# A change to a kernel

A Trainium2 kernel in raw Bass. Each change is traced through the code before it is run; then its result is given, and at the end why.

## The inputs

From the reference program:

~~~python
D_MODEL = 1024
BATCH = 1
SEQ = 256
DEPTH = 2
CTX_LEN = 256
GRID_W = 64
N_MOD = 6
RMS_EPS = 1e-6
NEG_INF = -1e30
D_POOL = D_MODEL // 2
POOL_WINDOWS = (2, 4, 8, 16)
D_POOL_GROUP = D_POOL // len(POOL_WINDOWS)
NA_HEAD_DIM = 64
D_NA = D_MODEL - D_POOL
NA_HEADS = D_NA // NA_HEAD_DIM
WIN_R = 8
WIN_C = 16
D_IN_EVEN = D_POOL + 3 * D_NA
RW_HEAD = 64
RW_HEADS = D_MODEL // RW_HEAD
DECAY_LORA = 64
AAA_LORA = 64
GATE_LORA = 128
GN_EPS = 64e-5
D_FF = 4 * D_MODEL
HEAD_DIM = 64
ROPE_DIM = HEAD_DIM // 4
ROPE_THETA = 500000.0
NORM_EPS = 1e-6
NEG_INF_2 = -1e30
FORCE_SCORE = 1e6
MOBA_HEADS = D_MODEL // (2 * HEAD_DIM)
MOBA_BLOCK = 256
MOBA_TOPK = 3
MOBA_QCHUNK = 32
DIFF_HEADS = D_MODEL // (4 * HEAD_DIM)
DIFF_VDIM = 2 * HEAD_DIM
DIFF_QCHUNK = 128
MOBA_W = MOBA_HEADS * HEAD_DIM
DIFF_QK_W = DIFF_HEADS * 2 * HEAD_DIM
DIFF_V_W = DIFF_HEADS * DIFF_VDIM
EVEN_IN = 3 * MOBA_W + 2 * DIFF_QK_W + DIFF_V_W
EVEN_MIX = MOBA_W + DIFF_V_W
NSA_GROUP = 4
CMP_BLOCK = 32
def setup_inputs(seed=0):
    out = dict(first_inputs(seed))
    for name, value in second_inputs(seed + 1).items():
        if name != "x":
            out[name + "_2"] = value
    return out
def setup_inputs(seed=0):
    import zlib
    import numpy as np
    out = dict(_drawn_inputs(seed))
    spreads = {}
    factors = {'ev_rpb': 8.0,
     'rw_w1': 8.0,
     'rw_w2': 8.0,
     'rw_a0': 3.521,
     'rw_a1': 4.479,
     'rw_a2': 4.112,
     'rw_kk': 3.099,
     'rw_lnb': 8.0,
     'norm1_g_2': 8.0,
     'norm2_g_2': 4.039,
     'final_g_2': 2.894,
     'ev_lambda_2': 8.0,
     'ev_subln_g_2': 8.0,
     'od_cmp_pos_2': 6.59,
     'od_cmp_b1_2': 8.0,
     'od_cmp_b2_2': 8.0,
     'moe_bg_2': 8.0,
     'moe_be_2': 8.0}
    for name, (base, spread) in spreads.items():
        noise = np.random.default_rng([zlib.crc32(name.encode()), seed]).standard_normal(out[name].shape)
        drawn = base * np.exp(spread * noise) if base else spread * noise
        out[name] = jnp.asarray(drawn.astype(out[name].dtype))
    for name, factor in factors.items():
        out[name] = (out[name] * factor).astype(out[name].dtype)
    return out
~~~

## The kernel

This version passes the check below. Parts that the changes do not touch are left out, as marked.

~~~python
import numpy as np
import concourse.bass as bass
from concourse import mybir
from contextlib import ExitStack
FP32 = mybir.dt.float32
FP32R = mybir.dt.float32r
INT32 = mybir.dt.int32
ALU = mybir.AluOpType
ACT = mybir.ActivationFunctionType
AX = mybir.AxisListType
P = 128
D = 1024
# ... lines 13 to 20 left out
CHUNK = 64
N_CHUNK = SEQ // CHUNK
PAIRS = KT
LEVELS = 6
# ... lines 25 to 155 left out
    taken = dict.fromkeys(g, 0)
# ... lines 157 to 205 left out
    row, col = t // GRID_W, t % GRID_W
# ... lines 207 to 216 left out
        self.at = {}
# ... lines 218 to 223 left out
        self.own = (None, 0)
        self.counter = None
        self.at_block = 0
        self.taken = {}
# ... lines 228 to 231 left out
    def step(self, *event, by=1, sem=None):
        s = sem or self.counter
        self.count[s] = self.count.get(s, 0) + by
        self.own = (s, self.count[s])
        if event:
            self.mark(*event)
        return self.semaphore(s), by
    def mark(self, *event):
        assert event not in self.events.at, event
        self.events.at[event] = self.own
    def wait_ge(self, name, value):
        if name is not None and self.reached.get(name, 0) < value:
            self.reached[name] = value
            self.eng.wait_ge(self.semaphore(name), value)
def bass_two_blocks(nc, weights, consts, params, small, bias, pool_inv, x_t, out_t, events):
    ctx = ExitStack()
    with ctx:
# ... lines 249 to 253 left out
        def after(*event):
            if not events.known:
                return None, 0
            return events.known[event]
# ... lines 258 to 265 left out
        ps = ctx.enter_context(nc.psum_tensor("banks", [P, 8, 512], FP32))
        def cn(name, a=0, w=None, rows=slice(0, P)):
            at, width = CONST_COLS[name]
            return CN[rows, at + a:at + (a + w if w else width)]
        def pr(name, a=0, w=None, rows=slice(0, P)):
            at, width = PARAM_COLS[name]
            return PR[rows, at + a:at + (a + w if w else width)]
# ... lines 273 to 280 left out
        def psum(bank, a=0, w=512, rows=slice(0, P)):
            return ps[rows, bank, a:a + w]
# ... lines 283 to 288 left out
        SMALL = ARENA - 6144
# ... lines 290 to 339 left out
        def take_bank(pe, key, banks=None):
            pool = banks or bank_state["open"]
            b = pool[bank_state["next"] % len(pool)]
            bank_state["next"] += 1
            if bank_state["holder"][b] is not None:
                pe.wait_ge(*after("taken", *bank_state["holder"][b]))
            bank_state["holder"][b] = key
            events.where[key] = b
            return b
        def bank_of(key):
            return events.where_known.get(key, 0)
# ... lines 351 to 377 left out
        class Splits:
# ... lines 379 to 385 left out
            def high(self, act, i):
# ... lines 387 to 392 left out
                nc.scalar.activation(self.pair(j)[0], slot(j, 0, SLOT), ACT.Copy).then_inc(*act.step("high", j))
            def low(self, v, i):
# ... lines 395 to 408 left out
            def columns(self, pe, j, width, a, out, tiles, high, low, start=True, stop=True, check=False, norm=None, seg=None,
                        parts=None):
                terms = [(0, high, "h_high"), (1, high, None), (0, low, "h_low")]
                for n, (part, x, ready) in enumerate(terms):
                    for k in range(tiles):
                        if norm and ready:
                            pe.wait_ge(*after(ready, norm, k, *([] if seg is None else [seg])))
# ... lines 416 to 472 left out
        def mod_copied(q, m, first, last):
            q.wait_ge(*after("mod_moved", m, 2 * last - 1))
            nc.scalar.activation(COPIES[m, first], psum(7), ACT.Copy).then_inc(*q.step("mod_copied", m, first))
# ... lines 476 to 491 left out
        def fold_vector(v, *event):
            v.wait_ge(*after("consts"))
            nc.vector.tensor_reduce(FOLD, cn("ident").rearrange("p (g h) -> p h g", g=4)[:, 0:24], AX.X, ALU.add).then_inc(
                *v.step(*event))
        def second_windows_vector(v):
# ... lines 497 to 500 left out
            nc.vector.tensor_copy(Z[:, 22:].rearrange("p (k w) -> p k w", w=32)[:, :, 1:2],
                                  SC[:, 16:24].unsqueeze(2)).then_inc(*v.step("windows_c2"))
# ... lines 503 to 548 left out
        def silu_c(act):
# ... lines 550 to 552 left out
            nc.scalar.activation(Z[:, 22:].rearrange("p (k w) -> p k w", w=32)[:, :, 0:2],
                                 pr("c").rearrange("p (k s) -> p k s", s=2), ACT.Silu).then_inc(*act.step())
            nc.scalar.activation(SC[:, 0:16], pr("c"), ACT.Silu).then_inc(*act.step())
            nc.scalar.activation(SC[:, 16:24], pr("c2"), ACT.Silu).then_inc(*act.step("silu_c"))
# ... lines 557 to 602 left out
        def rms_scalar(act, key, src, segs, inputs, meanwhile=None):
# ... lines 604 to 616 left out
        def rms_vector(v, key, src, segs, inputs, meanwhile=None):
# ... lines 618 to 697 left out
        def x_sums_tensor(pe, key, segs, unread=0):
# ... lines 699 to 704 left out
        def root_scalar(act, key, seg, at=0):
# ... lines 706 to 712 left out
        def y_out_scalar(act, key, segs, then=None):
            act.stage("y_out")
            for g in range(KT):
# ... lines 716 to 721 left out
                nc.scalar.activation(y_place(segs)(g), src, ACT.Copy).then_inc(*act.step("taken", key, g))
                if then is not None:
                    then(g)
        def x_squares_scalar(act, key, xkey, seg, x=XT):
# ... lines 726 to 730 left out
        def scaled_vector(v, key, m, half, seg, x=XT):
# ... lines 732 to 773 left out
        def normed_residual_vector(v, key, m, half, seg, x=XT):
# ... lines 775 to 799 left out
        def project_tensor(pe, key, name, moving, ready, segs, stage="project", banks=None, then=None):
# ... lines 801 to 818 left out
        def sums_behind(pe, key, segs, meanwhile=None):
# ... lines 820 to 828 left out
        def y_sums(pe, key, segs, meanwhile=None):
# ... lines 830 to 883 left out
                        ins = nc.tensor.transpose(psum(b, i * P, P, slice(0, w)), S[:, u % A.slots, col:col + w], cn("ident"))
# ... lines 885 to 1008 left out
        def att_scalar(act, A, after_exp={}, after_turned={}):
# ... lines 1010 to 1020 left out
            def turned(u):
# ... lines 1022 to 1024 left out
                for n in range(0, len(blocks), 4):
# ... lines 1026 to 1032 left out
                    for i, m, w in runs:
                        nc.scalar.activation(T[0:w, u % 2, (n + i) * P:(n + i + m) * P],
                                             psum(b, i * P, m * P, slice(0, w)), ACT.Copy).then_inc(*act.step())
                    act.mark("taken", A.name, "turned", u, n // 4)
                act.mark(A.name, "T", u)
            def out(u):
                act.wait_ge(*after(A.name, "out", u))
                nc.scalar.activation(A.place(u), psum(bank_of((A.name, "out", u)), 0, P), ACT.Copy).then_inc(*act.step("taken", A.name, "out", u))
# ... lines 1041 to 1062 left out
        class Attention:
# ... lines 1064 to 1076 left out
            def ready(self, u):
# ... lines 1078 to 1082 left out
        def half(h):
            return slice(HD * (h % 2), HD * (h % 2) + HD)
        def head_of(u):
            return 2 * (u // 4) + u % 2, u // 2 % 2
        QA = area(FREE, 4, 512)
        KA = area(FREE + 2048, 4, 512)
# ... lines 1089 to 1108 left out
        def load_low_rank(g):
# ... lines 1110 to 1115 left out
            g.eng.dma_start(LOW["g2"], small[:, 5120:6144]).then_inc(*g.step("gate_w2", by=16, sem="gate_w2_loaded"))
# ... lines 1117 to 1148 left out
        def pool_scalar(act):
            act.stage("pooling")
            for gi in range(4):
                act.wait_ge(*after("pool", gi))
                b = bank_of(("pool", gi))
                nc.scalar.activation(CAT[:, :, gi, :], psum(b).rearrange("p (s t) -> p s t", t=SEQ), ACT.Copy,
                                     scale=pr("pool_scale", gi, 1)).then_inc(*act.step("taken", "pool", gi))
# ... lines 1156 to 1201 left out
        def ev_place(g):
            if g < 4:
                return UP[:, g, :, 16:272]
            dst = QA[:, g - 4] if g < 8 else KA[:, g - 8]
            return dst.rearrange("p (s t) -> p s t", t=SEQ)
        def ev_in_scalar(act):
            act.stage("project_ev_in")
            act.wait_ge(*after("pads"))
            for n in range(8):
                EV_IN.high(act, n + EV_IN.ahead)
                if n < 6:
                    for g in (2 * n, 2 * n + 1):
                        act.wait_ge(*after("ev_in", g))
                        nc.scalar.activation(ev_place(g), psum(bank_of(("ev_in", g))).rearrange("p (s t) -> p s t", t=SEQ),
                                             ACT.Copy).then_inc(*act.step("taken", "ev_in", g))
                else:
                    for seg in range(2):
                        act.wait_ge(*after("ev_v", n - 6, seg))
                        nc.scalar.activation(VA[:, 2 * seg:2 * seg + 2, (n - 6) * 256:(n - 5) * 256],
                                             psum(bank_of(("ev_v", n - 6, seg))).rearrange("p (t c) -> p t c", c=256),
                                             ACT.Copy).then_inc(*act.step("taken", "ev_v", n - 6, seg))
# ... lines 1223 to 1226 left out
        class LatentAttention(Attention):
# ... lines 1228 to 1231 left out
            def ready(self, u):
# ... lines 1233 to 1327 left out
        def mlp0_scalar(act):
            act.stage("mlp0")
            for n in range(32):
# ... lines 1331 to 1334 left out
                if r < 4:
# ... lines 1336 to 1344 left out
                    for f in tiles:
                        act.wait_ge(*after("squared", f))
                        nc.scalar.activation(H8_HI[:, f % 8], H8[:, f % 8], ACT.Copy).then_inc(*act.step("quarter_high", f))
                        act.mark("hidden_high", q, f % 8)
                elif q == 0:
                    for g in (2 * r - 8, 2 * r - 7):
                        act.wait_ge(*after("x02_part", q, g))
                        nc.scalar.activation(YT[:, :, g, :], two(psum(bank_of(("x02_part", q, g)))), ACT.Copy).then_inc(*act.step("taken", "x02_part", q, g))
# ... lines 1353 to 1409 left out
        def mlp_split_scalar(act):
            act.stage("mlp_up")
            for i in range(16):
# ... lines 1413 to 1421 left out
                for f in (2 * i, 2 * i + 1):
                    act.wait_ge(*after("relu2", f))
                    nc.scalar.activation(HID_HI[:, f], RELU2[:, f % 3], ACT.Copy).then_inc(*act.step("hidden_high", f))
            act.stage("mlp_down")
            def y_tile(g):
# ... lines 1427 to 1430 left out
                nc.scalar.activation(YT[:, X, g, :], src, ACT.Copy).then_inc(*act.step("taken", "x12_down", g))
# ... lines 1432 to 1451 left out
        RR = area(0, KT, SEQ)
# ... lines 1453 to 1455 left out
        KR = area(20992, KT, 512)
        VP = area(25088, 8, PAIRS, HD)
        HW, HA = area(29184, 8, 2, CHUNK), area(SMALL + 5120, 8, 2, CHUNK)
        GH = area(16384, SEQ)
        LOW = {n: area(SMALL + 1024 * i, D) for i, n in enumerate(("w1", "a1", "g1", "w2", "a2", "g2"))}
# ... lines 1461 to 1467 left out
        def wk_tile(g, low=False):
            j = block_of["wk"][g // 2]
            w = RING_LO[j % N_SLOTS][:, :] if low else slot(j, 0, SLOT)
            return w.rearrange("p (k i c) -> p k i c", i=2, c=P)[:, :, g % 2, :]
        def wk_high(act, tiles):
            for g in tiles:
# ... lines 1474 to 1476 left out
                nc.scalar.activation(WK_HI[g % 3], wk_tile(g), ACT.Copy).then_inc(*act.step("wk_high", g))
        def wk_low(v, tiles):
            for g in tiles:
                v.wait_ge(*after("wk_high", g))
                nc.vector.tensor_tensor(wk_tile(g, low=True), wk_tile(g), WK_HI[g % 3], ALU.subtract).then_inc(
                    *v.step("wk_low", g))
        def mix_k_high(act):
            for k in range(KT):
                act.wait_ge(*after("mix", "k", k))
                nc.scalar.activation(K_HI[:, :, k, :], MIX[1][:, :, k, :], ACT.Copy).then_inc(*act.step("mix_k_high", k))
# ... lines 1487 to 1491 left out
        def wk_tensor(pe):
# ... lines 1493 to 1498 left out
            def term(g, k, low_w, low_x):
                return nc.tensor.matmul(psum(bank_of(("wk", g))), wk_tile(g, low=True)[:, k, :] if low_w else WK_HI[g % 3][:, k, :],
# ... lines 1501 to 1535 left out
        def mixes_vector(v):
            v.stage("mixes")
            def mixed_tile(i, k):
                n, mu, segs = MIX_ORDER[i]
                sg = seg_of(segs)
                nc.vector.scalar_tensor_tensor(MIX[i % 2][:, sg, k, :], XX[:, sg, k, :],
                                               pr("mu", mu * KT + k, 1), HT[:, sg, k, :], ALU.mult, ALU.add).then_inc(*v.step("mix", n, k))
# ... lines 1543 to 1559 left out
            for i, (n, mu, segs) in enumerate(MIX_ORDER):
# ... lines 1561 to 1580 left out
                if n == "w":
                    for low, out in (([3], 1), ([4, 5], 3), ([6, 7], 5), ([], 7)):
                        wk_low(v, low)
# ... lines 1584 to 1597 left out
        def rw_out(q, name, tiles, copy):
            q.stage("project_" + name)
            for g in tiles:
                q.wait_ge(*after(name, g))
                w = SEQ if name == "wr" else 512
                dst = RR[:, g] if name == "wr" else KR[:, g]
                copy(dst, psum(bank_of((name, g)), 0, w)).then_inc(*q.step("taken", name, g))
                q.mark(name + "_out", g)
        def rwv_out(q, share, copy, then):
            for jj in range(4):
# ... lines 1608 to 1611 left out
                for late in range(2):
                    src = psum(b, 0, 512, half(late)).rearrange("p (t a o i) -> p t a o i", t=2, o=2, i=HD)
                    dst = VP[:, 4 * seg:4 * seg + 4].rearrange("p (t c) a i -> p t c a i", c=2)[:, :, late, 2 * jj:2 * jj + 2]
                    for odd in range(2):
                        copy(dst[half(odd)], src[:, :, :, odd, :]).then_inc(*q.step())
# ... lines 1617 to 1622 left out
        def heads_vector(v):
            v.wait_ge(*v.own)
            nc.vector.memset(HEADS, 0.0).then_inc(*v.step())
            nc.vector.tensor_reduce(HEAD_OF, cn("ident").rearrange("p (g h) -> p h g", g=4)[:, 0:16], AX.X, ALU.add).then_inc(
                *v.step())
            v.wait_ge(*v.own)
            nc.vector.tensor_copy(HEADS[:, 14:142].rearrange("p (g h) -> p g h", g=4)[:, :, 0:2],
                                  cn("heads", 14, 2).unsqueeze(1).to_broadcast([P, 4, 2])).then_inc(*v.step("heads"))
# ... lines 1631 to 1634 left out
        def spread_part(t, group, spread, roots):
            rows = slice(32 * group, 32 * group + 16)
            return spread[rows, t * P:(t + 1) * P], roots[rows]
        def spread_vector(v, spread):
            nc.vector.tensor_copy(spread.rearrange("p (a b) -> p a b", b=HD),
                                  HEAD_OF.unsqueeze(2).to_broadcast([P, 16, HD])).then_inc(*v.step())
        def features_tensor(pe):
# ... lines 1642 to 1671 left out
            def low_rank(n, w, mix, segs):
# ... lines 1673 to 1675 left out
                for k in range(KT):
                    pe.wait_ge(*after("mix", n, k))
                    ins = nc.tensor.matmul(psum(b, 0, len(segs) * SEQ), LOW[w][:, k * P:(k + 1) * P],
# ... lines 1679 to 1720 left out
        def features_scalar(act):
            def squares(tiles):
                for t in tiles:
                    act.wait_ge(*after("wk_out", t))
                    nc.scalar.activation(root_of(t), KR[:, t], ACT.Square, scale=pr("kk", t, 1)).then_inc(*act.step("kk_squares", t))
# ... lines 1726 to 1740 left out
            for n, fn, dst in (("w", ACT.Tanh, HW), ("a", ACT.Copy, HA)):
                act.wait_ge(*after("low_" + n))
                src = psum(bank_of(("low_" + n,))).rearrange("p (a b) -> p a b", b=CHUNK)
                nc.scalar.activation(dst[half(0), :, 0, :], src[half(0)], fn).then_inc(*act.step())
                for c in range(8):
                    nc.scalar.activation(dst[half(1), c, 1, :], src[half(1), place_of(c, 1)], fn).then_inc(*act.step())
# ... lines 1747 to 1768 left out
        def removal_key_vector(v, tiles):
            v.wait_ge(*after("low_g"))
            v.wait_ge(*v.own)
            for t in tiles:
                v.wait_ge(*after("kk_spread", t))
                nc.vector.scalar_tensor_tensor(KK[:, t], KR[:, t], pr("kk", t, 1), psum(bank_of(("kk_spread", t))),
                                               ALU.mult, ALU.mult).then_inc(*v.step("taken", "kk_spread", t))
        DECAY = float(np.exp(-0.5))
        at = 4096
        WK = {}
        for n, dims in (("B", (2, PAIRS, 64)), ("G", (2, PAIRS, 64)), ("AR", (2, PAIRS, 128)), ("BM", (2, PAIRS, 128)),
                        ("GM", (2, PAIRS, 128)), ("Y", (PAIRS, SEQ)), ("KS", (PAIRS, SEQ))):
# ... lines 1781 to 1783 left out
        at = 30208
        for n in ("E", "A", "L", "BN", "C", "S"):
            WK[n] = area(at, 2, PAIRS, 64)
# ... lines 1787 to 1793 left out
        for i, n in enumerate(("X", "XI", "Z", "U", "GN")):
            WK[n] = slots_area(1024 * i, 2, PAIRS, 64)
        AR_OF = [WK["AR"], slots_area(5120, 2, PAIRS, 128)]
        XI_OF = [WK["XI"], slots_area(7168, 2, PAIRS, 64)]
# ... lines 1798 to 1806 left out
        WORK_BANKS, INVERSE_BANKS = [0, 1, 2, 3, 4], [5, 6]
# ... lines 1808 to 1810 left out
            return 3 - c if c < 4 else 11 - c
        def flat(v):
            return v.rearrange("p a b -> p (a b)")
        def bank3(key, w=64):
            return psum(bank_of(key)).rearrange("p (a b) -> p a b", b=w)
        def pairs_matmul(pe, key, terms, width=64, pairs=range(PAIRS), ready=()):
            b = take_bank(pe, key, WORK_BANKS)
            for e in ready:
                pe.wait_ge(*after(*e))
            for n, p in enumerate(pairs):
                for h in range(2):
                    r = half(h)
                    ts = terms(p, r)
                    for i, (lhs, rhs) in enumerate(ts):
# ... lines 1825 to 1846 stand in the diff
            pe.stage("recurrence")
            pe.wait_ge(*after("taken", "low_a"))
            pe.wait_ge(*after("taken", "low_w"))
            def raws(c):
                for n, low, hid in (("w_raw", "w2", HW), ("a_raw", "a2", HA)):
                    for part in range(2):
# ... lines 1853 to 1860 stand in the diff
                AR = AR_OF[c % 2][:, d]
                for i, pairs in enumerate(order_parts(c)):
                    pairs_matmul(pe, (n, c, d, i), lambda p, r: [(x[r, p, :], AR[r, p, 0:w])], w, pairs,
                                 [(made, c, d), ("rho", c, d)])
            def seed(c, d):
                key, b = ("inverse_sum", c, d), INVERSE_BANKS[d]
                if bank_state["holder"][b] is not None:
                    pe.wait_ge(*after("taken", *bank_state["holder"][b]))
                bank_state["holder"][b] = key
                events.where[key] = b
                if c:
                    return
                pe.wait_ge(*after("inverse_t", c, d, 0))
                nc.tensor.matmul(psum(b), cn("ident"), flat(XI_OF[c % 2][:, d]), start=True, stop=True).then_inc(
                    *pe.step("seed", c, d))
            def grow(c, d, lv):
# ... lines 1877 to 1881 left out
                for p in range(PAIRS):
# ... lines 1883 to 1887 left out
            def value_turned(part):
                b = take_bank(pe, ("vt", part), WORK_BANKS)
                I = cn("ident64")
                for n in range(2):
                    p = 2 * part + n
                    for c in range(4):
                        for h in range(2):
                            ins = nc.tensor.matmul(psum(b, n * SEQ + c * 64, 64, half(h)), VP[half(h), 4 + c, p, :],
                                                   I[half(h), :], start=True, stop=True)
                ins.then_inc(*pe.step("vt", part))
            def bonus(part):
                b = take_bank(pe, ("bonus", part), WORK_BANKS)
# ... lines 1900 to 1903 left out
            def gate(part):
                b = take_bank(pe, ("gate", part), WORK_BANKS)
                pe.wait_ge(*after("taken", "low_g"))
                pe.wait_ge(*after("gate_w2"))
                for n in range(2):
                    t = 2 * part + n
                    ins = nc.tensor.matmul(psum(b, n * SEQ, SEQ), LOW["g2"][:, t * P:(t + 1) * P], GH, start=True, stop=True)
# ... lines 1911 to 1921 left out
            for c in range(8):
                main = c >= 4
                for lv in range(1, LEVELS):
                    for d in range(2):
                        X_, BM = WK["X"][:, d], bm_of(c, d)
                        pairs_matmul(pe, ("z", c, d, lv), lambda p, r: [(BM[r, p, 0:64], X_[r, p, :])],
                                     ready=[("bm_out", c, d), ("inverse", c, d, lv - 1)])
# ... lines 1929 to 1933 left out
                    if lv in (1, 4):
                        d = 0 if lv == 1 else 1
                        AR, GM, S, cc = AR_OF[c % 2][:, d], gm_of(c, d), WK["S"][:, d], place_of(c, d)
                        pairs_matmul(pe, ("w", c, d),
                                     lambda p, r: ([(AR[r, p, 0:64], S[r, p, :])] if c else [])
                                     + [(GM[r, p, 0:64], VP[r, cc, p, :])],
                                     ready=[("gm_out", c, d), ("wv_out", 0), ("wv_out", 1)]
# ... lines 1941 to 1944 left out
                    if lv in (2, 3) and c < 7:
                        d = lv - 2
                        pairs_turned(pe, ("bn", c, d), WK["B"][:, d])
                        pairs_turned(pe, ("gn", c, d), WK["G"][:, d])
# ... lines 1949 to 1954 left out
                for d in range(2):
                    XI, W = XI_OF[c % 2][:, d], WK["U"][:, d]
                    pairs_matmul(pe, ("u", c, d), lambda p, r: [(XI[r, p, :], W[r, p, :])],
                                 ready=[("w_out", c, d), ("inverse_t", c, d, LEVELS - 1)])
# ... lines 1959 to 1964 left out
                for d in range(2):
                    AR, BM, GM, S, U = AR_OF[c % 2][:, d], bm_of(c, d), gm_of(c, d), WK["S"][:, d], WK["Z"][:, d]
                    BN, GN, cc = WK["BN"][:, d], WK["GN"][:, d], place_of(c, d)
                    if c < 7:
                        pairs_matmul(pe, ("s", c, d),
                                     lambda p, r: [(BN[r, p, :], U[r, p, :]), (GN[r, p, :], VP[r, cc, p, :])],
                                     ready=[("u_out", c, d), ("bn_out", c, d), ("gn_out", c, d)])
                    if main:
                        pairs_matmul(pe, ("y", c, d), lambda p, r: [(S[r, p, :], AR[r, p, 64:128]),
                                                                    (U[r, p, :], BM[r, p, 64:128]),
                                                                    (VP[r, cc, p, :], GM[r, p, 64:128])],
                                     ready=[("u_out", c, d)])
                if c < 6:
                    raws(c + 2)
        def wkv_scalar(act, first):
            act.stage("recurrence")
            def sigmoids(c):
                load_table(act, ACT.Sigmoid)
                for d in range(2):
                    for n, buf in (("w_in", WK["L"][:, d]), ("a_in", WK["A"][:, d])):
                        act.wait_ge(*after(n, c))
                        nc.scalar.activation(flat(buf), flat(buf), ACT.Sigmoid).then_inc(*act.step(n + "_sig", c, d))
# ... lines 1987 to 1996 left out
            def system_out(n, dst, c, d):
                act.wait_ge(*after(n, c, d))
                nc.scalar.activation(WK[dst][:, d], bank3((n, c, d)), ACT.Copy).then_inc(*act.step("taken", n, c, d))
                act.mark(n + "_out", c, d)
            def seeded(c, d):
                act.wait_ge(*after("inverse_t", c, d, 0))
                act.wait_ge(*after("inverse_t", c - 1, d, LEVELS - 1))
                nc.scalar.activation(psum(INVERSE_BANKS[d]), flat(XI_OF[c % 2][:, d]), ACT.Copy).then_inc(
                    *act.step("seeded", c, d))
            def gate_out(part):
                act.wait_ge(*after("gate", part))
                act.wait_ge(*after("gamma", 7, 1))
                nc.scalar.activation(GATE[:, 2 * part:2 * part + 2], psum(bank_of(("gate", part))).rearrange(
                    "p (a b) -> p a b", b=SEQ), ACT.Copy).then_inc(*act.step("taken", "gate", part))
            def inverse_out(c, d, lv):
                act.wait_ge(*(after("inverse", c, d, lv) if lv < LEVELS - 1 else after("grown", c, d, lv)))
                nc.scalar.activation(flat(XI_OF[c % 2][:, d]), psum(INVERSE_BANKS[d]), ACT.Copy).then_inc(
# ... lines 2014 to 2020 left out
            for c in range(8):
# ... lines 2022 to 2025 left out
                for lv in range(1, LEVELS):
# ... lines 2027 to 2036 left out
                    if lv < 5 and not ahead:
# ... lines 2038 to 2040 left out
                        nc.scalar.activation(VT[:, 2 * part:2 * part + 2], psum(bank_of(("vt", part))).rearrange(
                            "p (a b) -> p a b", b=SEQ), ACT.Copy).then_inc(*act.step("taken", "vt", part))
                    if lv in (2, 3) and ahead:
                        d = lv - 2
                        turned_out(act, ("bn", c, d), WK["BN"][:, d])
                        act.mark("bn_out", c, d)
                        turned_out(act, ("gn", c, d), WK["GN"][:, d])
# ... lines 2048 to 2053 left out
                for d in range(2):
                    system_out("u", "Z", c, d)
                if not ahead:
                    for part in range(2, 4):
                        gate_out(part)
        def wkv_vector(v, part):
            v.stage("recurrence")
            mul, add, sub = ALU.mult, ALU.add, ALU.subtract
            tt, stt = nc.vector.tensor_tensor, nc.vector.scalar_tensor_tensor
            def over_steps(name, d=0):
                return pr(name, d * KT, KT).unsqueeze(2).to_broadcast([P, PAIRS, 64])
            def tokens(c, d):
                return slice(place_of(c, d) * CHUNK, place_of(c, d) * CHUNK + CHUNK)
            def x_tokens(c, d):
                return slice(tokens(c, d).start - SEQ, tokens(c, d).stop - SEQ)
            def raw_in(c):
                for n, buf, bias_name in (("w", WK["L"], "w0"), ("a", WK["A"], "a0")):
                    bias_ = pr(bias_name).rearrange("p (d a) -> p a d", d=2)
                    for part in range(2):
                        own = slice(4 * part, 4 * part + 4)
                        v.wait_ge(*after(n + "_raw", c, part))
                        tt(buf[:, :, own, :].rearrange("p d a i -> p a d i"),
                           psum(bank_of((n + "_raw", c, part))).rearrange("p (a d i) -> p a d i", d=2, i=CHUNK),
                           bias_[:, own, :].unsqueeze(3).to_broadcast([P, 4, 2, CHUNK]), add).then_inc(
                               *v.step("taken", n + "_raw", c, part))
                    v.mark(n + "_in", c)
            def running(c, d):
                E, L, C = (WK[n][:, d] for n in ("E", "L", "C"))
                v.wait_ge(*after("w_in_sig", c, d))
                nc.vector.tensor_tensor_scan(flat(C), cn("scan_keep"), flat(L), 0.0, mul, add).then_inc(*v.step())
                v.wait_ge(*v.own)
                if d == 0:
                    tt(E, C, L, sub).then_inc(*v.step())
                else:
                    tt(E, C[:, :, 63:64].to_broadcast([P, PAIRS, 64]), C, sub).then_inc(*v.step())
                    v.wait_ge(*v.own)
                    tt(C, E, L, add).then_inc(*v.step())
                v.mark("running", c, d)
            def erased(c, d):
                E, A, L, B = (WK[n][:, d] for n in ("E", "A", "L", "B"))
                AR, kk = AR_OF[c % 2][:, d], KK[:, :, tokens(c, d)]
                v.wait_ge(*after("before", c, d))
                tt(AR[:, :, 0:64], kk, E, mul).then_inc(*v.step("alpha", c, d))
# ... lines 2097 to 2103 stand in the diff
                stt(flat(B), flat(E), -1.0, flat(A), mul, mul).then_inc(*v.step("beta", c, d))
            def written(c, d):
                main = c >= 4
                E, A, L, C, G = (WK[n][:, d] for n in ("E", "A", "L", "C", "G"))
                AR, k = AR_OF[c % 2][:, d], KR[:, :, tokens(c, d)]
                if main:
                    v.wait_ge(*after("decay", c, d))
                    tt(AR[:, :, 64:128], RR[:, :, x_tokens(c, d)], C, mul).then_inc(*v.step())
                v.mark("rho", c, d)
                v.wait_ge(*v.own)
                stt(E, A, 1.0, over_steps("ka"), sub, mul).then_inc(*v.step())
# ... lines 2115 to 2121 stand in the diff
                    if c < 6:
                        nc.vector.tensor_copy(ks, E).then_inc(*v.step())
                    else:
                        tt(ks, ks, E, add).then_inc(*v.step())
                tt(G, E, L, mul).then_inc(*v.step("gamma", c, d))
            def state(c, d):
                main = c >= 4
                S = WK["S"][:, d]
                end = DEND[:, c % 2, d].unsqueeze(2).to_broadcast([P, PAIRS, 64])
                if main:
                    v.wait_ge(*after("y", c, d))
                    ys = WK["Y"][:, :, x_tokens(c, d)]
                    src = bank3(("y", c, d))
                    if c < 6:
                        nc.vector.tensor_copy(ys, src).then_inc(*v.step("taken", "y", c, d))
# ... lines 2137 to 2142 left out
                if c:
                    tt(S, S, bank3(("s", c, d)), add).then_inc(*v.step("taken", "s", c, d))
                    v.wait_ge(*v.own)
                    tt(S, S, end, mul).then_inc(*v.step("state", c, d))
                else:
                    tt(S, bank3(("s", c, d)), end, mul).then_inc(*v.step("taken", "s", c, d))
                    v.mark("state", c, d)
            def masked(name, c, d, dst):
                w = 128 if c >= 4 else 64
                for i, pairs in enumerate(order_parts(c)):
                    n = len(pairs)
                    mask = cn("order", d * 128, w).unsqueeze(1).to_broadcast([P, n, w])
                    v.wait_ge(*after(name, c, d, i))
                    src = psum(bank_of((name, c, d, i)), 0, n * w).rearrange("p (a b) -> p a b", b=w)
                    tt(dst[:, pairs[0]:pairs[0] + n, 0:w], src, mask, mul).then_inc(*v.step("taken", name, c, d, i))
                v.mark(name + "_out", c, d)
            def first_inverse(c, d):
                XI, bm = XI_OF[c % 2][:, d], bm_of(c, d)
                I = cn("ident64").unsqueeze(1).to_broadcast([P, PAIRS, 64])
                first = cn("first_level", 64 * (1 - d), 64).unsqueeze(1).to_broadcast([P, PAIRS, 64])
# ... lines 2163 to 2167 left out
                tt(XI, XI, I, add).then_inc(*v.step("inverse_t", c, d, 0))
# ... lines 2169 to 2198 left out
            for c in range(8):
                ahead = c < 7
                for lv in range(1, LEVELS):
                    for d in range(2):
                        mask = cn("later_levels", (d * 5 + lv - 1) * 64, 64).unsqueeze(1).to_broadcast([P, PAIRS, 64])
                        v.wait_ge(*after("z", c, d, lv))
                        tt(WK["Z"][:, d], bank3(("z", c, d, lv)), mask, mul).then_inc(*v.step("taken", "z", c, d, lv))
# ... lines 2206 to 2210 left out
                    if lv < 5 and not ahead:
                        for t in (2 * lv - 2, 2 * lv - 1):
                            stt(RKS[:, t], RR[:, t], pr("rk", t, 1), WK["KS"][:, t], mul, mul).then_inc(*v.step("rks", t))
# ... lines 2214 to 2228 left out
                if not ahead:
                    spread_vector(v, Y_SPREAD)
                    stt(CENTRE, cn("block_ones"), -1.0 / HD, cn("ident"), mul, add).then_inc(*v.step("centre"))
                    for t in range(KT):
                        v.wait_ge(*after("taken", "gate", t // 2))
                        stt(VT[:, t], VT[:, t], pr("lnb", t, 1), GATE[:, t], add, mul).then_inc(*v.step())
# ... lines 2235 to 2273 left out
        def readout_vector(v):
            v.stage("readout")
            stt, tt = nc.vector.scalar_tensor_tensor, nc.vector.tensor_tensor
            for t in range(KT):
                v.wait_ge(*after("yc_square", t // 2))
                stt(YL[:, t], psum(bank_of(("yc", t // 2)), (t % 2) * SEQ, SEQ), pr("lng", t, 1), GATE[:, t],
# ... lines 2280 to 2284 left out
            for part in range(4):
                two = slice(2 * part, 2 * part + 2)
# ... lines 2287 to 2295 left out
        def rope_tensor(pe, key, raw, g, ready):
            b = take_bank(pe, (key + "_rot", g))
            pe.wait_ge(*after(*ready))
            nc.tensor.matmul(psum(b, 0, SEQ), cn("swap"), raw, start=True, stop=True).then_inc(*pe.step(key + "_rot", g))
        def rope_pool(g_, key, g, raw, dst, ready):
            g_.wait_ge(*after(*ready))
            nc.gpsimd.tensor_tensor(dst, raw, cn("cos"), ALU.mult).then_inc(*g_.step(key + "_cos", g))
        def rope_vector(v, key, g, raw, dst):
# ... lines 2304 to 2307 left out
            nc.vector.tensor_tensor(dst, dst, raw, ALU.add).then_inc(*v.step(key + "_roped", g))
# ... lines 2309 to 2335 left out
        def ev2_scalar(act):
            act.stage("project_ev2")
            for i, (kind, n) in enumerate(E2_BLOCKS):
                EV2.high(act, i + EV2.ahead)
                if kind == "t":
                    for g in (2 * n, 2 * n + 1):
                        act.wait_ge(*after("e2", g))
                        nc.scalar.activation(RAW[:, g], psum(bank_of(("e2", g)), 0, SEQ), ACT.Copy).then_inc(*act.step("taken", "e2", g))
# ... lines 2344 to 2346 left out
                "p (a b) -> p a b", b=256), ACT.Copy).then_inc(*act.step("taken", "e2v", n))
# ... lines 2348 to 2357 left out
        def ev2_vector(v):
            v.stage("project_ev2")
            lp = pr("lam")
            nc.vector.tensor_tensor(LF[:, 0:1], lp[:, 0:1], lp[:, 1:2], ALU.mult).then_inc(*v.step())
            nc.vector.tensor_tensor(LF[:, 1:2], lp[:, 2:3], lp[:, 3:4], ALU.mult).then_inc(*v.step("lambda_products"))
            for i in range(len(E2_BLOCKS)):
                EV2.low(v, i + EV2.ahead)
# ... lines 2365 to 2373 left out
        def causal_pieces(n, col, dst, qt):
            full = [(n, col, dst, P, None)] if qt else []
            return full + [(n, col + qt * P, dst + qt * P, P, cn("causal"))]
        class CausalAttention(Attention):
# ... lines 2378 to 2381 left out
            def ready(self, u):
# ... lines 2383 to 2401 left out
        class DifferentialAttention(CausalAttention):
# ... lines 2403 to 2421 left out
            def values(self, u):
                h, qt = divmod(u, 2)
                return slice(0, P), [VV[:, i, 512 + h * P:512 + (h + 1) * P] for i in range(qt + 1)]
# ... lines 2425 to 2444 left out
        def subln_vector(v, h):
            if h == 0:
                nc.vector.tensor_scalar(LF[:, 10:11], pr("subln"), 1.0 - LAMBDA_INIT, None, ALU.mult).then_inc(*v.step())
# ... lines 2448 to 2456 left out
        PLACES_R = rounded("places", 18432, 2, WINDOWS * P)
# ... lines 2458 to 2465 left out
        at = 24064
# ... lines 2467 to 2508 left out
                    ins = nc.tensor.transpose(psum(turned[n], (k % 4) * P, P), tile, cn("ident"))
# ... lines 2510 to 2525 left out
            nc.tensor.matmul(psum(b, 0, 4), sort_const("earlier"), G[:, 0], start=True, stop=True)
            nc.tensor.matmul(psum(b, 4, 4), sort_const("earlier"), G[:, 1], start=True, stop=False)
# ... lines 2528 to 2578 left out
                    ins = nc.tensor.transpose(psum(b, h * P, P), AE[:, u % 3, h * P:(h + 1) * P], cn("ident"))
# ... lines 2580 to 2651 left out
        def moe_vector(v, l):
# ... lines 2653 to 2656 left out
            def step(ins):
                ins.then_inc(*v.step())
                v.wait_ge(*v.own)
            bias_ = pr("router_b", l * 20, 20)
            for t in range(2):
                v.wait_ge(*after("route", l, t))
                tt(R["logits"][:, t], psum(bank_of(("route", l, t)), 0, 20), bias_, ALU.add).then_inc(
# ... lines 2664 to 2680 left out
            step(nc.vector.tensor_reduce(R["own"], R["big"].rearrange("p t g e -> p t e g"), AX.X, ALU.add))
# ... lines 2682 to 2694 left out
            tt(R["at"], psum(b, 0, 8).rearrange("p (a b) -> p a b", b=4),
               R["starts"][:, 0:4].unsqueeze(1).to_broadcast([P, 2, 4]), ALU.add).then_inc(*v.step("taken", "counts", l))
# ... lines 2697 to 2701 left out
            def one_hot(a, n):
                slots = sort_const("slot").unsqueeze(1).unsqueeze(1).to_broadcast([P, 2, n, P])
                own = R["places"][:, :, a:a + n].unsqueeze(3).to_broadcast([P, 2, n, P])
                dst = PLACES_R[:, :, a * P:(a + n) * P].rearrange("p t (w s) -> p t w s", s=P)
# ... lines 2706 to 2789 left out
        def moe_scalar(act, l):
            act.stage(f"router{l}")
            R = ROUTE
            for n in (0, 2, 1, 3):
                t, c = n // 2, slice((n % 2) * 512, (n % 2) * 512 + 512)
                act.wait_ge(*after("h_t", l, n))
                nc.scalar.activation(TOK[0][:, t, c], psum(bank_of(("h_t", l, n))), ACT.Copy).then_inc(
                    *act.step("token_high", l, n))
            load_table(act, ACT.Exp)
            for k in range(0, KT, 2):
                act.wait_ge(*after("pair", l, k))
                nc.scalar.activation(XS[:, :, k, 0:SEQ], psum(bank_of(("pair", l, k))).rearrange("p (a b) -> p a b", b=SEQ),
                                     ACT.Copy).then_inc(*act.step("taken", "pair", l, k))
            MOE[l].high(act, 0)
            for k in range(KT):
                act.wait_ge(*after("rest", l, k, 0))
                nc.scalar.activation(XS[:, 0, k, SEQ:], psum(bank_of(("rest", l, k, 0)), 0, 3 * P), ACT.Copy).then_inc(
# ... lines 2807 to 2817 left out
            def slots_high(w):
# ... lines 2819 to 2821 left out
                for n, b in enumerate(y_banks(w)):
                    nc.scalar.activation(YS[0][:, w % 2, n * 512:n * 512 + 512], psum(b), ACT.Copy).then_inc(
                        *act.step("slots_y_high", l, w, n))
            for u in range(N_UNITS):
# ... lines 2826 to 2831 left out
                if u == 1:
                    for n in range(3):
                        act.wait_ge(*after("places_t", l, n))
                        m = min(2, WINDOWS - 2 * n)
                        nc.scalar.activation(PLACES_T[:, 2 * n:2 * n + m, :], psum(bank_of(("places_t", l, n)), 0, m * SEQ).rearrange(
                            "p (a b) -> p a b", b=SEQ), ACT.Copy).then_inc(*act.step("taken", "places_t", l, n))
# ... lines 2838 to 2845 left out
                nc.scalar.activation(AT_HI[:, u % 3], psum(b, 0, SEQ), ACT.Copy).then_inc(*act.step("hidden_t_high", l, u))
# ... lines 2847 to 2898 left out
        def od_scalar(act):
            act.stage("project_od")
            for b_, (kind, n) in enumerate(OD_BLOCKS):
# ... lines 2902 to 2907 left out
                if kind == "q":
                    for g in (2 * n, 2 * n + 1):
                        act.wait_ge(*after("odq", g))
                        nc.scalar.activation(RQ[:, g], psum(bank_of(("odq", g)), 0, SEQ), ACT.Copy).then_inc(*act.step("taken", "odq", g))
# ... lines 2912 to 2922 left out
                "p (a b) -> p a b", b=256), ACT.Copy).then_inc(*act.step("taken", "odv", n))
# ... lines 2924 to 2996 left out
        def compress_scalar(act):
            act.stage("compress")
            for which in range(2):
                for ft in range(2):
                    act.wait_ge(*after("cmp", which, ft, 1))
                    nc.scalar.activation(HC[:, which, ft], psum(bank_of(("cmp", which, ft)), 0, 4 * N_CMP),
                                         ACT.Gelu_apprx_tanh, bias=pr("cmp_b1", which * 2 + ft, 1)).then_inc(*act.step("taken", "cmp", which, ft))
                    act.mark("cmp_hidden", which, ft)
            act.wait_ge(*after("cmp_k2"))
            nc.scalar.activation(KC, psum(bank_of(("cmp_k2",)), 0, 4 * N_CMP), ACT.Identity,
                                 bias=pr("cmp_b2k")).then_inc(*act.step("taken", "cmp_k2"))
        def compress_vector(v):
# ... lines 3009 to 3011 left out
            nc.vector.tensor_tensor(VC[r], psum(bank_of(("cmp_v2",)), 0, 256, r).rearrange("p (a b) -> p a b", b=HD),
                                    pr("cmp_b2v", rows=r).unsqueeze(1).to_broadcast([N_CMP, 4, HD]), ALU.add).then_inc(*v.step("taken", "cmp_v2"))
        CW = area(FREE + 4300, 32, 32)
# ... lines 3015 to 3042 left out
        def compressed_maxima(v):
# ... lines 3044 to 3048 left out
            for odd in range(2):
                src = psum(bank_of(("compressed", odd)), 0, 256).rearrange("p (a q n) -> p a q n", q=2, n=16)
                dst = CW[:, 16 * odd:16 * odd + 16, :].rearrange("p (a q) n -> p a q n", q=2)
# ... lines 3052 to 3056 left out
            nc.vector.tensor_tensor(w, w, CM[:, 0, :].unsqueeze(2).to_broadcast([P, 32, N_CMP]), ALU.subtract).then_inc(
                *v.step("compressed_max"))
        def compressed_weights(v):
# ... lines 3060 to 3070 left out
            nc.vector.tensor_tensor(w, w, CM[:, 1, :].unsqueeze(2).to_broadcast([P, 32, N_CMP]), ALU.mult).then_inc(
# ... lines 3072 to 3076 left out
        def compressed_out(act):
            act.wait_ge(*after("taken", "cmp_v2"))
            for i in range(1, 4):
                nc.scalar.activation(VC[32 * i:32 * i + N_CMP], VC[0:N_CMP], ACT.Copy).then_inc(*act.step())
            for part in range(2):
                act.wait_ge(*after("compressed_turned", part))
                nc.scalar.activation(CT[:, 4 * part:4 * part + 4, :].rearrange("p a b -> p (a b)"),
                                     psum(bank_of(("compressed_turned", part))), ACT.Copy).then_inc(
                    *act.step("taken", "compressed_turned", part))
            act.mark("compressed_out")
        class SparseAttention(Attention):
# ... lines 3088 to 3096 left out
            def ready(self, u):
# ... lines 3098 to 3401 left out
~~~

## The check

Each version is built for the chip and then run in the instruction-level simulator with its race detector on. The run must end, and the outputs must be finite and agree with the reference within bounds. A version can fail by a data race, a semaphore race, a deadlock, NaN or inf, wrong values, a read of memory that it has not written, or a refusal by the build. The simulator fills memory that was never written with NaN and refuses most reads of bytes that still belong to an earlier tile.

## Change 1, to the kernel above

~~~diff
--- before.py
+++ after.py
@@ -1825,22 +1825,16 @@
                         ins = nc.tensor.matmul(psum(b, n * width, width, r), lhs, rhs, start=(i == 0),
                                                stop=(i == len(ts) - 1))
             ins.then_inc(*pe.step(*key))
-        def pairs_turned(pe, key, src, ready=()):
-            for part in range(2):
-                b = take_bank(pe, key + (part,), WORK_BANKS)
-                for e in ready:
-                    pe.wait_ge(*after(*e))
-                for n in range(4):
-                    ins = nc.tensor.transpose(psum(b, n * P, P, slice(0, 64)), src[:, 4 * part + n, :], cn("ident"))
-                ins.then_inc(*pe.step(*key, part))
+        def pairs_turned(pe, key, src):
+            b = take_bank(pe, key, WORK_BANKS)
+            I = cn("ident64")
+            for p in range(PAIRS):
+                for h in range(2):
+                    ins = nc.tensor.matmul(psum(b, p * 64, 64, half(h)), src[half(h), p, :], I[half(h), :], start=True, stop=True)
+            ins.then_inc(*pe.step(*key))
         def turned_out(act, key, dst):
-            for part in range(2):
-                act.wait_ge(*after(*key, part))
-                src = psum(bank_of(key + (part,)), 0, 512, slice(0, 64)).rearrange("p (a h i) -> p a h i", h=2, i=64)
-                for h in range(2):
-                    nc.scalar.activation(dst[half(h), 4 * part:4 * part + 4, :], src[:, :, h, :], ACT.Copy).then_inc(
-                        *act.step())
-                act.mark("taken", *key, part)
+            act.wait_ge(*after(*key))
+            nc.scalar.activation(dst, bank3(key), ACT.Copy).then_inc(*act.step("taken", *key))
         def order_parts(c):
             return [range(0, 4), range(4, 8)] if c >= 4 else [range(PAIRS)]
         def wkv_tensor(pe, part):
@@ -1853,8 +1847,9 @@
                         b = take_bank(pe, (n, c, part), WORK_BANKS)
                         for i in range(4):
                             p = 4 * part + i
-                            ins = nc.tensor.matmul(psum(b, i * P, P), LOW[low][:, p * P:(p + 1) * P],
-                                                   hid[:, c].rearrange("p a b -> p (a b)"), start=True, stop=True)
+                            for d in range(2):
+                                ins = nc.tensor.matmul(psum(b, i * P + d * CHUNK, CHUNK), LOW[low][half(d), p * P:(p + 1) * P],
+                                                       hid[half(d), c, d, :], start=True, stop=True)
                         ins.then_inc(*pe.step(n, c, part))
             def orders(n, c, d, x, made):
                 w = 128 if c >= 4 else 64
@@ -2097,7 +2092,7 @@
                 v.wait_ge(*after("inverse_decay", c, d))
                 v.wait_ge(*after("a_in_sig", c, d))
                 if c:
-                    v.wait_ge(*after("bn", c - 1, d, 1))
+                    v.wait_ge(*after("bn", c - 1, d))
                 v.wait_ge(*v.own)
                 tt(E, kk, L, mul).then_inc(*v.step())
                 v.wait_ge(*v.own)
@@ -2115,7 +2110,7 @@
                 v.wait_ge(*v.own)
                 stt(E, E, 1.0, k, add, mul).then_inc(*v.step())
                 if c:
-                    v.wait_ge(*after("gn", c - 1, d, 1))
+                    v.wait_ge(*after("gn", c - 1, d))
                 v.wait_ge(*v.own)
                 if main:
                     ks = WK["KS"][:, :, x_tokens(c, d)]
~~~

### Trace

1. The hunks, in order.
 - `pairs_turned`: two banks of four transposes become one bank with 16 identity matmuls; `ready` is dropped; the event is now `key`, no longer `key + (part,)`.
 - `turned_out`: four half-partition copies become one copy of `bank3(key)`, with event `("taken", *key)`.
 - `raws`: each K=128 matmul of width 128 becomes two K=64 matmuls of width 64, one per `d`, with operands on `half(d)`.
 - `erased` and `written`: the waits drop the trailing `1` for "bn" and "gn".

2. Values of the turn. The old transpose put `src[64h+i, p, m]` at partition m, column `64h+i`, and the copies moved it to `dst[64h+m, p, i]`. The new line `psum(b, p * 64, 64, half(h)), src[half(h), p, :], I[half(h), :]` computes lhsT.T @ rhs, so `out[64h+m, 64p+n]` is the sum over k of `src[64h+k,p,m]*I[64h+k,n]`, which is `src[64h+n,p,m]`. That is the same array. `cn("ident64")` must be an identity in both halves; `value_turned` indexes it as `I[half(h), :]` for the same purpose, and `first_inverse` adds it across 128 partitions.

3. Space and coverage of that bank. p=0 gives columns 0:64, p=3 gives 192:256, p=7 gives 448:512. With h=0 and 1, all 128 partitions by 512 columns are written, exactly 2 KiB per partition. `bank3` views it as [128, 8, 64], and `WK["BN"][:, d]` is [128, 8, 64]. The copy reads nothing unwritten.

4. Do the two halves of a turn collide in PSUM? h=0 reads rows 0-63 and writes partitions 0-63; h=1 reads rows 64-127 and writes partitions 64-127. These are different quadrants of the bank, which the Trainium skill's PSUM page gives as the unit of collision. `pairs_matmul` places its halves likewise. Every matmul is its own start/stop group, so clearing written bits loses no sum.

5. Event names. `take_bank(pe, key, WORK_BANKS)` records holder `("bn", c, d)`; the next taker of that bank waits on `after("taken", "bn", c, d)`; `act.step("taken", *key)` marks precisely that. `turned_out` waits on `("bn", c, d)`, which `pe.step(*key)` marks. The following `act.mark("bn_out", c, d)` takes the last own step, now the single copy. Names agree for c=0, a middle c=3 and the last turned c=6. Another caller passing `ready` could only be in unprinted lines; the two printed calls pass none.

6. Overwrites of B and G. At c=1, `erased` waits on `("bn", 0, d)`, whose increment is on the last of 16 matmuls; matmuls complete in program order, so all reads of B are over. "gn" is alike for G. At c=7 the waits name c=6, which the `c < 7` branch produced. c=0 skips them by `if c`.

7. Overwrites of BN and GN. `s` of c-1 reads BN and is queued on the PE before the turn for c. The copy waits for the turn, which completes after it. One act increment replaces four, and `step` counts by itself.

8. Could fewer banks per turn make a cycle? Bank choice is rotation over five WORK_BANKS. Each turn takes one bank instead of two, so the holder waited for is five takes back and no nearer in program order. Nothing printed makes a turn's release depend on a later take.

9. Values of `raws`. `features_scalar` writes `dst[half(0), :, 0, :]` and `dst[half(1), c, 1, :]`. The old K=128 product over both `d` blocks therefore relied on the opposite blocks being zero. The new one uses `hid[half(d), c, d, :]` only, which are the written blocks. Output column `i*128 + d*64` matches `"p (a d i)"` in `raw_in`. i=0: columns 0:64 and 64:128; i=3: 384:448 and 448:512. Widths, starts 0 and 64, and coverage are legal. The waits on `("taken", "low_a")` and `("taken", "low_w")` precede the reads.

10. Do the two `d` matmuls of `raws` collide? The d=0 operands start at partition 0 with K=64, so row tile 0; the d=1 operands start at 64, so the row tile at 64. The lhs has 128 columns, so each writes `psum(b, ...)` with the default `rows=slice(0, P)`: all four quadrants of the same bank b. For c=0, part=0, i=0 they are adjacent on the PE with no wait between them, and the pattern alternates through i=3.

11. Does in-order issue or completion close step 10? The tensor-engine page of the Trainium skill says matmuls on different row tiles run concurrently, starting about 4 ns apart and ending in order. Ordered ends do not stop overlapping writes. The PSUM page says that different row tiles may not access one bank at the same time and that software must synchronise them; two such writes into one bank and quadrant were measured to raise the collision error at four or more fp32 columns. Here each has 64 columns. Disjoint columns do not help, because the unit is bank by quadrant. This differs from step 4, where outputs are in different partition halves.

12. Is there a line that separates them? `for d in range(2)` contains only the matmul; the single `take_bank` precedes all eight, and the increment follows all eight. The old K=128 form occupied all rows, so no two row tiles were live. Elsewhere the kernel keeps `("compressed", odd)` in two banks though each uses only 256 columns, which would fit one; its matmuls are not printed, so the reason stays open.

13. Weighing. The turns, their events and the values of `raws` all hold. The one fault found is the pair of row tiles in `raws`, met at the start of the recurrence on the first chunk: unordered writes to one PSUM bank and quadrant. The numbers would be right if the simulator runs PE instructions serially, so a pass remains possible if its detector does not model row tiles. The forecast is a race reported as a PSUM bank conflict.

Verdict before the run: it fails with a data race (chance of passing: 38 in 100).

### Result

The version failed with a data race.

~~~text
PsumBankConflict: PSUM bank conflict (core 0): PE WRITE(banks) and the earlier PE WRITE(banks) both use PSUM bank 1, partitions 0-31, and nothing orders them: the earlier instruction is PE instruction #3216 and engine PE is only synchronized with PE instructions through #3210. PSUM collision: two Tensor Engine matmuls from different row tiles (stationary operands at SBUF partitions 0 and 64, tiling mode 64x128) write the same PSUM bank quadrant (partitions 0-127 and 0-127) without ordering. The PE array runs different row tiles of one tiling mode concurrently; on trn2 this is NRT error 1004 (PSUM_COLLISION) at 4 or more fp32 columns per matmul and silently wrong sums at 1-2 columns.
Prior Instruction I-5249 :  PE Matmult wait:S[removal_key_vector]>=6 out=[dt.float32@banks_set+512:[[4096, 128], [1, 64]]] in=[dt.float32@arena_set+29184:[[40100, 64], [1, 64]], dt.float32@arena_set+37028:[[40100, 64], [1, 128]]] start_tensor_calc=True stop_tensor_calc=True tile_size=(64, 128) tile_position=(0, 0) 
Current Instruction I-5250 :  PE Matmult out=[dt.float32@banks_set+576:[[4096, 128], [1, 64]]] in=[dt.float32@arena_set+2595648:[[40100, 64], [1, 64]], dt.float32@arena_set+2603428:[[40100, 64], [1, 128]]] start_tensor_calc=True stop_tensor_calc=True tile_size=(64, 128) tile_position=(64, 0) 
~~~

## Trying a fix

Step 10 found this fault. I-5249 at `tile_position=(0, 0)` and I-5250 at `(64, 0)` are the `raws` pair for `i` = 0: banks offsets 512 and 576, both in bank 1 over all partitions. The later row tile needs a completion wait.

~~~diff
--- before.py
+++ after.py
@@ -1846,9 +1846,12 @@
                     for part in range(2):
                         b = take_bank(pe, (n, c, part), WORK_BANKS)
-                        for i in range(4):
-                            p = 4 * part + i
-                            for d in range(2):
+                        for d in range(2):
+                            for i in range(4):
+                                p = 4 * part + i
                                 ins = nc.tensor.matmul(psum(b, i * P + d * CHUNK, CHUNK), LOW[low][half(d), p * P:(p + 1) * P],
                                                        hid[half(d), c, d, :], start=True, stop=True)
+                            if d == 0:
+                                ins.then_inc(*pe.step())
+                                pe.wait_ge(*pe.own)
                         ins.then_inc(*pe.step(n, c, part))
             def orders(n, c, d, x, made):
~~~

Four matmuls of row tile 0 now end with an increment, and the PE waits for it before four of row tile 64 write the same bank. Columns and values stay the same. Each bank adds one unnamed count, which `step` carries into later events. The wait names an increment already issued, so it cannot deadlock. The remaining risk is a fault in the turns or in unprinted lines that the first message hid. Chance of passing: 85 in 100.

The patched version passed the check.

The run confirms the cure in the simulator; the patched version was not run on a chip. In each bank, the `d` = 1 matmuls now start after the `d` = 0 ones have completed. The split into K=64 halves stays, but the overlap of the two row tiles within a bank is given up. Restoring the K=128 matmul in `raws` would be another place to mend, at the price of that hunk and with a need for zero opposite blocks.

## Why change 1 failed

The Trainium skill's PSUM page gives the rule: TensorE writes from different row tiles into one bank and quadrant need software to order them. Before the change, each K=128 matmul in `raws` used all the rows, so no second row tile existed. A chip would be harmed: the page reports status 1004 for such writes at four or more fp32 columns, and each matmul here has 64.

The trace in hindsight. Steps 10 and 11 decided it and hold. The first result settles step 13's doubt whether the checker models row tiles: it does. The patched version keeps the new `pairs_turned` and `turned_out`, so step 4's reading holds in the check: row tiles writing different partition halves of one bank are accepted. Step 9's zero blocks are inferred from the old product, since their fill is not printed. Step 12's remark on `("compressed", odd)` stays open, its matmuls being left out.

To carry over. When a matmul is split along K into matmuls on different row tiles, such as halves at partitions 0 and 64, check that no two row tiles of one tiling mode write the same PSUM bank and quadrant without a completion wait or an explicit drain between them; disjoint columns and in-order completion do not make that safe.
